# A change to a kernel

A Trainium2 kernel in raw Bass. Each change is traced through the code before it is run; then its result is given, and at the end why.

## The inputs

From the reference program:

~~~python
D_MODEL = 1024
BATCH = 1
SEQ = 1024
DEPTH = 1
CTX_LEN = 256
GRID_W = 64
D_MIX = D_MODEL
GLA_WIDTH = D_MIX // 2
CONV_WIDTH = D_MIX // 4
POOL_WIDTH = D_MIX - GLA_WIDTH - CONV_WIDTH
GLA_HEADS = 4
GLA_DV = GLA_WIDTH // GLA_HEADS
GLA_DK = GLA_DV // 2
GLA_KEY_WIDTH = GLA_HEADS * GLA_DK
GATE_RANK = 16
GATE_TAU = 16.0
CHUNK = 64
CONV_K = 3
CONV_HEADS = 4
POOL_WINDOWS = (2, 4, 8, 16)
POOL_GROUP = POOL_WIDTH // len(POOL_WINDOWS)
D_FF = 4 * D_MODEL
N_MOD = 6
EPS = 1e-6
Q_OFF = 0
K_OFF = Q_OFF + GLA_KEY_WIDTH
V_OFF = K_OFF + GLA_KEY_WIDTH
G_OFF = V_OFF + GLA_WIDTH
R_OFF = G_OFF + 2 * GATE_RANK
CB_OFF = R_OFF + GLA_WIDTH
CC_OFF = CB_OFF + CONV_WIDTH
CH_OFF = CC_OFF + CONV_WIDTH
P_OFF = CH_OFF + CONV_WIDTH
IN_COLS = P_OFF + POOL_WIDTH
kernel_name = 'hybrid_gla_conv_pool_dit_trunk'
_drawn_inputs = setup_inputs
def setup_inputs(seed: int = 0) -> dict:
    key = jax.random.key(seed)
    ks = jax.random.split(key, 20)
    f32 = jnp.float32
    nrm = lambda k, shape, s: jax.random.normal(k, shape, f32) * s
    return {
        'x': nrm(ks[0], (BATCH, SEQ, D_MODEL), 1.0),
        'c': nrm(ks[1], (BATCH, D_MODEL), 1.0),
        'ctx': nrm(ks[2], (BATCH, CTX_LEN, D_MODEL), 1.0),
        'c_ctx': nrm(ks[3], (D_MODEL,), 1.0),
        'w_mod': nrm(ks[4], (DEPTH, D_MODEL, N_MOD * D_MODEL), 0.5 * D_MODEL ** -0.5),
        'b_mod': nrm(ks[5], (DEPTH, N_MOD * D_MODEL), 0.02),
        'norm1_w': 1.0 + nrm(ks[6], (DEPTH, D_MODEL), 0.02),
        'norm2_w': 1.0 + nrm(ks[7], (DEPTH, D_MODEL), 0.02),
        'w_in': nrm(ks[8], (DEPTH, D_MODEL, IN_COLS), D_MODEL ** -0.5),
        'gla_gate_w': nrm(ks[9], (DEPTH, 2, GATE_RANK, GLA_KEY_WIDTH), GATE_RANK ** -0.5),
        'gla_gate_b': jax.random.uniform(ks[10], (DEPTH, 2, GLA_KEY_WIDTH), f32, 1.0, 5.0),
        'gla_norm_w': 1.0 + nrm(ks[11], (DEPTH, GLA_DV), 0.02),
        'conv_w': nrm(ks[12], (DEPTH, CONV_K, CONV_WIDTH), CONV_K ** -0.5),
        'pool_w': nrm(ks[13], (DEPTH, len(POOL_WINDOWS), POOL_GROUP, POOL_GROUP), POOL_GROUP ** -0.5),
        'pool_scale': 1.0 + nrm(ks[14], (DEPTH, POOL_WIDTH), 0.02),
        'w_out': nrm(ks[15], (DEPTH, D_MIX, D_MODEL), D_MIX ** -0.5),
        'w_mlp1': nrm(ks[16], (DEPTH, D_MODEL, D_FF), D_MODEL ** -0.5),
        'w_mlp2': nrm(ks[17], (DEPTH, D_FF, D_MODEL), D_FF ** -0.5),
        'final_norm_w': 1.0 + nrm(ks[18], (D_MODEL,), 0.02),
    }
def setup_inputs(seed=0):
    import zlib
    import numpy as np
    out = dict(_drawn_inputs(seed))
    spreads = {}
    factors = {'norm1_w': 6.302,
     'norm2_w': 41.263,
     'gla_gate_w': 2.749,
     'gla_norm_w': 64.0,
     'pool_scale': 64.0,
     'final_norm_w': 8.427,
     'ctx': 5.58,
     'c_ctx': 8.0,
     'gla_gate_b': 3.481}
    for name, (base, spread) in spreads.items():
        noise = np.random.default_rng([zlib.crc32(name.encode()), seed]).standard_normal(out[name].shape)
        drawn = base * np.exp(spread * noise) if base else spread * noise
        out[name] = __import__('jax').numpy.asarray(drawn.astype(out[name].dtype))
    for name, factor in factors.items():
        out[name] = (out[name] * factor).astype(out[name].dtype)
    return out
~~~

## The kernel

This version passes the check below. Parts that the changes do not touch are left out, as marked.

~~~python
from contextlib import ExitStack
import concourse.bass as bass
from concourse import mybir
F32 = mybir.dt.float32
F32R = mybir.dt.float32r
U8 = mybir.dt.uint8
U32 = mybir.dt.uint32
ALU = mybir.AluOpType
ACT = mybir.ActivationFunctionType
P = 128
D = 1024
KT = D // P
N = 1024
NC = 256
NA = N + NC
HALF = 512
HEADS, DK, DV = 4, 64, 128
CH = 64
NCH = N // CH
TT = N // P
SEG = 64
NSEG = N // SEG
PADW = SEG + 16
WINDOWS = (2, 4, 8, 16)
# ... lines 25 to 29 left out
KIB = 1024
# ... lines 31 to 45 left out
def put_all(first, step, *jobs):
    for n, job in enumerate(jobs):
        put((first + step * n) // KT, (first + step * n) % KT, *job)
for _h in range(HEADS):
    for _i, _s in enumerate((2, 5, 7)):
# ... lines 51 to 72 left out
    put(11, 5 + 2 * _i, "pl", 1, _i)
IN_GATES = ((0, 1), (2, 3, 4), (5, 6, 7), (8, 9, 10))
MOD_SLOT = {41 + 5 * _i // 2: 11 + _i for _i in range(21)}
for _g, _q in enumerate((27, 53, 73, 93)):
    put(_q // 8, _q % 8, "md", _g)
for _jobs in PLAN.values():
# ... lines 79 to 84 stand in the diff
OUT_DVE = 5
OUT_ORDER = (0, 1, 5, 2, 3, 6, 4, 7)
BANKED = ("vt", "kt", "kc", "cs", "u", "A", "ns", "pl", "md")
SMALL = [(_name, _j) for _j in range(KT // 2) for _name in ("rows", "turn")]
for _t in range(NPROJ):
    for _s in range(KT):
        SMALL += [job for job in PLAN.get((_t, _s), ()) if job[0] in BANKED]
S_OF = {job: s for s, job in enumerate(SMALL)}
COLS = {}
_at = 0
for _name, _w in (("cc", 2 * KT), ("bmod", 6 * KT), ("n1", KT), ("n2", KT), ("fw", KT), ("gb", 4),
                  ("gnw", 1), ("cw", 6), ("ps", 2), ("eps", 1), ("one", 1),
                  ("ident", P), ("ones", P), ("inv", 2 * SEG), ("maskf", P), ("maskb", P), ("pw", 2 * P)):
# ... lines 98 to 101 left out
def hybrid_trunk(nc, wstream, wg_in, wm1, wm2, xt, ct, small_in, gw_in, out):
    ctx = ExitStack()
    with ctx:
        cursor = [(nc.sbuf_base + 63) // 64 * 64]
        def at(name, shape, dt, offset):
            return nc.alloc_sbuf_tensor_at(name, shape, dt, offset=offset)
        def area(nbytes):
            start = cursor[0]
            cursor[0] += (nbytes + 31) // 32 * 32
            assert cursor[0] <= nc.sbuf_usable_end, cursor
            return start
        raw = at("raw", [P, 2, KT, P], F32, area(8 * KIB))
        w_hi = at("w_hi", [P, 2, KT, P], F32R, area(8 * KIB))
        w_lo = at("w_lo", [P, 2, KT, P], F32R, area(8 * KIB))
# ... lines 116 to 122 stand in the diff
            return small[0:rows, a:b]
        def one_col(name, i, rows=slice(0, P)):
            return small[rows, COLS[name][0] + i:COLS[name][0] + i + 1]
        ident, ones = col("ident"), col("ones")
        silu_c = at("silu_c", [P, 2 * KT], F32, area(64))
        csig = at("csig", [P, 2 * KT], F32, area(64))
        ab1 = at("ab1", [P, KT, 4], F32, area(KT * 16))
# ... lines 130 to 138 left out
        EARLY = area(4 * KIB)
        gw = at("gw", [P, HEADS, P], F32, EARLY)
        gw_parts = at("gw_parts", [P, HEADS, P], F32R, EARLY)
        gmask = at("gmask", [P, NA], U8, EARLY + 2 * KIB)
        a_f = at("a_f", [P, 4, P], F32, EARLY)
        a_b = at("a_b", [P, 4, P], F32, EARLY + 2 * KIB)
        VCT1 = area(2 * KIB)
        vct1 = at("vct1", [P, HEADS * DV], F32, VCT1)
        a_sum = at("a_sum", [P, 4, P], F32, VCT1)
        ZB = area(16 * KIB)
        ZC = area(16 * KIB)
        ZA = area(16 * KIB)
        ZD = area(8 * KIB)
        ZE = area(16 * KIB)
        ZT = area(16 * KIB)
        ZF = cursor[0]
        assert nc.sbuf_usable_end - ZF >= 18 * KIB, nc.sbuf_usable_end - ZF
        xs = at("xs", [P, KT, NA], F32, ZB)
# ... lines 157 to 163 stand in the diff
        vtok = at("vtok", [P, TT, HEADS * DV], F32, ZC)
        ku = at("ku", [P, HEADS, N], F32, ZA)
        t1 = at("t1", [P, NA], F32, ZD)
        ktok = at("ktok", [P, 2, TT, P], F32, ZD)
        vtmp = at("vtmp", [P, NA], F32, ZE)
        mbuf = at("mbuf", [P, 2, N], F32, ZE + 8 * KIB)
        vct0 = at("vct0", [P, HEADS * DV], F32, ZE + 5 * KIB)
        ypool = at("ypool", [P, 2, N], F32, ZE)
        yconv = at("yconv", [P, 2, N], F32, ZE + 8 * KIB)
        tst = at("tst", [P, 2, NCH, DV], F32, ZT)
        zsb = at("zsb", [P, NA], F32R, ZF)
        kctok = at("kctok", [P, HEADS, 2, P], F32, ZF)
        kuc = at("kuc", [P, HEADS, NC], F32, ZF + 9 * KIB)
        macc = at("macc", [P, N], F32, ZF + 5 * KIB)
        t2 = at("t2", [P, NA], F32, ZF + 13 * KIB)
        gw_hi = at("gw_hi", [P, HEADS, P], F32R, ZF + 13 * KIB)
        upad = at("upad", [P, NSEG, PADW], F32, ZF)
        cpad = at("cpad", [P, NSEG, PADW], F32, ZF + 13 * KIB)
        zpad = at("zpad", [P, NSEG, SEG + 2], F32, ZF)
        rsig = at("rsig", [P, N], F32, ZF + 5 * KIB)
        sqo = at("sqo", [P, N], F32, ZF + 10 * KIB)
        rso = at("rso", [P, N], F32, ZF + 14 * KIB)
        early_hi = at("early_hi", [P, 2, N], F32R, ZA)
        early_lo = at("early_lo", [P, 2, N], F32R, ZA + 8 * KIB)
        X = at("X", [P, KT, N], F32, ZB)
        h_hi = at("h_hi", [P, KT, N], F32R, ZA)
        h_lo = at("h_lo", [P, KT, N], F32R, ZA + 32 * KIB)
        ZG = ZA + 64 * KIB
        assert nc.sbuf_usable_end - ZG >= 10 * KIB
        sq2 = at("sq2", [P, N], F32, ZG)
        acc2 = at("acc2", [P, N], F32, ZG + 4 * KIB)
        rs2 = at("rs2", [P, N], F32, ZG)
        xg = at("xg", [P, KT, N], F32, ZA + 32 * KIB)
# ... lines 197 to 199 left out
        sm = ctx.enter_context(nc.psum_tensor("sm", [P, 2, HALF], F32))
        def sem(name):
            return ctx.enter_context(nc.semaphore(name))
# ... lines 203 to 209 left out
        wmod_loaded = [sem(f"wmod_loaded{j}") for j in range(KT // 2)]
# ... lines 211 to 219 left out
        hi_made = sem("hi_made")
        split_done = sem("split_done")
        tile_done = sem("tile_done")
        main_free = [sem("main_free0"), sem("main_free1")]
        ctx_free = [sem("ctx_free0"), sem("ctx_free1")]
        small_done = sem("small_done")
# ... lines 226 to 231 stand in the diff
        rs1_made = sem("rs1_made")
        x_scaled_pool = sem("x_scaled_pool")
        h1_made = sem("h1_made")
        h1_hi = sem("h1_hi")
        h1_lo = sem("h1_lo")
        gate_min = sem("gate_min")
# ... lines 238 to 278 left out
        def chain(eng, s):
            count = [0]
            def link(ins):
                count[0] += 1
                ins.then_inc(s, 1)
                eng.wait_ge(s, count[0])
            return link
# ... lines 286 to 289 left out
        def small_freed(s):
            return small_free[s % 2], s // 2 + 1
# ... lines 292 to 304 left out
            return (yconv[:, k - 4, :] if k < 6 else ypool[:, k - 6, :]), (lambda ap: ap)
        def mix_parts(k):
            n = MIX_ORDER.index(k)
            return (early_hi[:, n, :], early_lo[:, n, :]) if n < 2 else (a_hi[:, k, :], a_lo[:, k, :])
        block = ctx.enter_context(nc.Block())
        @block.sync
# ... lines 311 to 317 stand in the diff
                sp.dma_start(raw[:, t % 2, :, :].rearrange("p k c -> p (k c)"), wstream[t]).then_inc(raw_loaded[t % 2], 16)
            def load_mod(n):
# ... lines 320 to 334 stand in the diff
            for t in range(1, 4):
                load_tile(t)
            sp.wait_ge(h1_lo, KT)
            slot = {n: KT * (j + 1) + 1 for j, part in enumerate(IN_GATES) for n in part}
            slot.update({n: q for q, n in MOD_SLOT.items()})
# ... lines 340 to 343 left out
            sp.wait_ge(o_done, 2 * HEADS)
            sp.dma_start(X[:, 0:4, :], xt[0:4].rearrange("k p n -> p k n")).then_inc(x2_loaded[0], 16)
            load_tile(T_OUT + 2)
            sp.wait_ge(lo_made, KT)
            sp.dma_start(X[:, 4:8, :], xt[4:8].rearrange("k p n -> p k n")).then_inc(x2_loaded[1], 16)
            load_tile(T_OUT + 3)
            with sp.Fori(T_OUT // 2 + 2, NSTREAM // 2) as i:
                for b in range(2):
                    sp.wait_ge(split_done, i * 2 + (b - 1))
                    sp.dma_start(raw[:, b, :, :].rearrange("p k c -> p (k c)"),
                                 wstream[bass.ds(i * 2 + b, 1)].rearrange("a p c -> p (a c)")).then_inc(raw_loaded[b], 16)
            for half in range(2):
                cols = slice(half * HALF, (half + 1) * HALF)
                for k in OUT_ORDER:
                    if k < OUT_DVE:
                        sp.wait_ge(out_made, half * OUT_DVE + k + 1)
                    else:
                        sp.wait_ge(out_made_act, half * (KT - OUT_DVE) + k - OUT_DVE + 1)
                    sp.dma_start(out[k][:, cols], X[:, k, cols]).then_inc(out_stored, 16)
            sp.wait_ge(out_stored, 16 * 2 * KT)
# ... lines 364 to 369 stand in the diff
            pool.wait_ge(wg_loaded, 16)
            hi, lo = wg_parts[:, :, 0:2 * RANK], wg_parts[:, :, 2 * RANK:4 * RANK]
            link(pool.tensor_scalar(hi, wg[:, :, :], 1.0, None, ALU.mult))
            pool.tensor_tensor(lo, wg[:, :, :], hi.bitcast(F32), ALU.subtract).then_inc(wg_split, 1)
            def split(b, n, linked):
                pool.tensor_tensor(w_hi[:, b, :, :], raw[:, b, :, :], ones.unsqueeze(1).broadcast_to([P, KT, P]),
                                   ALU.mult).then_inc(linked, 1)
# ... lines 377 to 379 left out
            for t in range(NPROJ):
# ... lines 381 to 384 left out
                if PROJ[t] == "P0":
                    pool.wait_ge(small_done, S_OF[("cs", 1)] + 1)
# ... lines 387 to 390 left out
                if t >= 2 and PROJ[t - 2] in ("P0", "P1"):
# ... lines 392 to 396 left out
                    link(pool.tensor_tensor(y, y, small[:, a:a + SEG].unsqueeze(1).broadcast_to([P, NSEG, SEG]), ALU.mult))
# ... lines 398 to 401 left out
                if t == 0:
                    pool.wait_ge(rs1_made, 1)
                    for k in range(NORM1_DVE, KT):
                        pool.tensor_tensor(xs[:, k, :], xs[:, k, :], rs1[:, :], ALU.mult).then_inc(x_scaled_pool, 1)
# ... lines 406 to 419 left out
            def scale_blocks(half):
                cols = slice(half * HALF, (half + 1) * HALF)
                pool.wait_ge(rs2_made, half + 1)
                for k in H2_POOL[half]:
                    pool.wait_ge(xg_made, xg_count(k, half))
                    pool.tensor_tensor(xg[:, k, cols], xg[:, k, cols], rs2[:, cols], ALU.mult).then_inc(h2_scaled_pool, 1)
# ... lines 426 to 432 left out
            for half in range(2):
                cols = slice(half * HALF, (half + 1) * HALF)
                pool.wait_ge(rs3_made, half + 1)
                for k in range(OUT_DVE, KT):
                    pool.tensor_tensor(X[:, k, cols], X[:, k, cols], rs2[:, cols], ALU.mult).then_inc(out_scaled, 1)
        @block.tensor
        def _(pe):
# ... lines 440 to 443 left out
            def product(bank, slot, parts, order=range(KT), ready=None, after=None):
                for n, k in enumerate(order):
                    if ready is not None:
                        ready(n, k)
                    first, last = n == 0, n == KT - 1
# ... lines 449 to 453 left out
                    if after is not None and not last:
                        after(k)
                ins.then_inc(tile_done, 1)
            def half_product(bank, slot, parts, half, order=range(KT), ready=None, within=None):
                for n, k in enumerate(order):
# ... lines 459 to 468 left out
            def squares_summed(acc_made, nth, s_out, half):
                pe.wait_ge(acc_made, KT + half)
                cols = slice(half * HALF, (half + 1) * HALF)
                pe.matmul(sm[:, half, :], ones, acc2[:, cols], start=True, stop=False)
                pe.wait_ge(sq_last, 2 * nth + half + 1)
                pe.matmul(sm[:, half, :], ones, sq2[:, cols], start=False, stop=True).then_inc(s_out, 1)
            def context_product(m, w_h, w_l, rows):
                for k in range(KT):
                    for w, x, begin, end in ((w_h, c_hi, k == 0, False), (w_h, c_lo, False, False),
                                             (w_l, c_hi, False, k == KT - 1)):
                        ins = pe.matmul(ob[0:rows, (m % 2) * HALF:(m % 2) * HALF + NC], w(k), x[:, k, :],
                                        start=begin, stop=end)
                return ins
            def modulation_rows(j):
                s = S_OF[("rows", j)]
                if s >= 2:
# ... lines 485 to 492 stand in the diff
                if s >= 2:
# ... lines 494 to 506 stand in the diff
                    pe.matmul(main[:, 1, half * HALF:(half + 1) * HALF], ones, squares[:, half * HALF:(half + 1) * HALF],
# ... lines 508 to 513 stand in the diff
                pe.wait_ge(*small_freed(s - 2))
                return s % 2
            def v_to_tokens(h, i):
                b = begin_small(("vt", h, i))
                m = M_OF[f"V{h}"]
                pe.wait_ge(*main_freed(m))
                pe.wait_ge(*ctx_freed(m))
                for q in range(4 if i < 2 else 2):
                    ins = pe.transpose(sm[:, b, q * P:(q + 1) * P], vtmp[:, (4 * i + q) * P:(4 * i + q + 1) * P], ident)
                ins.then_inc(small_done, 1)
            def k_to_tokens(h, i):
                b = begin_small(("kt", h, i))
                pe.wait_ge(*main_freed(M_OF[f"K{h // 2}"]))
                for q in range(4):
                    ins = pe.transpose(sm[:, b, q * P:(q + 1) * P], ku[:, h, (4 * i + q) * P:(4 * i + q + 1) * P], ident)
                ins.then_inc(small_done, 1)
            def kc_to_tokens(p):
                b = begin_small(("kc", p))
                pe.wait_ge(*ctx_freed(M_OF[f"K{p}"]))
                for hh in range(2):
                    for q in range(2):
                        ins = pe.transpose(sm[:, b, (2 * hh + q) * P:(2 * hh + q + 1) * P],
                                           kuc[:, 2 * p + hh, q * P:(q + 1) * P], ident)
                ins.then_inc(small_done, 1)
            def context_state(p):
                b = begin_small(("cs", p))
                pe.wait_ge(*small_freed(S_OF[("kc", p)]))
                pe.wait_ge(*small_freed(S_OF[("vt", 3, 2)]))
                for hh in range(2):
                    h = 2 * p + hh
                    for q, v in enumerate((vct0, vct1)):
                        ins = pe.matmul(sm[:, b, hh * DV:(hh + 1) * DV], kctok[:, h, q, :], v[:, h * DV:(h + 1) * DV],
                                        start=(q == 0), stop=(q == 1))
                ins.then_inc(small_done, 1)
            def updates(h, n):
                b = begin_small(("u", h, n))
                for i in range(2):
                    pe.wait_ge(*small_freed(S_OF[("kt", h, i)]))
                    pe.wait_ge(*small_freed(S_OF[("vt", 3, i)]))
                rows = slice((n % 2) * CH, (n % 2 + 1) * CH)
# ... lines 554 to 556 left out
                ins.then_inc(small_done, 1)
            def scores(h, i, d):
                b = begin_small(("A", h, i, d))
                rows = slice(d * DK, (d + 1) * DK)
# ... lines 561 to 564 left out
                ins.then_inc(small_done, 1)
# ... lines 566 to 582 left out
            def head_sums(h, i):
                b = begin_small(("ns", h, i))
                pe.wait_ge(sqo_made, h + 1)
                pe.matmul(sm[:, b, :], ones, sqo[:, i * HALF:(i + 1) * HALF], start=True, stop=True).then_inc(small_done, 1)
            def pool_product(i, half):
# ... lines 588 to 591 left out
                pe.matmul(sm[:, b, :], small[:, a:a + P], ypool[:, i, half * HALF:(half + 1) * HALF],
                          start=True, stop=True).then_inc(small_done, 1)
            def mod_product(g):
# ... lines 595 to 598 left out
                ins.then_inc(small_done, 1)
            jobs = {"vt": v_to_tokens, "kt": k_to_tokens, "kc": kc_to_tokens, "cs": context_state, "u": updates,
                    "A": scores, "O": outputs, "ns": head_sums, "pl": pool_product, "md": mod_product}
            def gate_products(j):
# ... lines 603 to 610 left out
                pe.matmul(ob[:, (m % 2) * HALF:(m % 2) * HALF + NC], gw_parts[:, j, :], zsb[:, N:NA], start=True, stop=True)
# ... lines 612 to 615 left out
            def first_products(k):
                pe.wait_ge(h1_lo, k + 1)
                begin, end = k == 0, k == KT - 1
                def both(m, rows, w, x, c, b, e):
                    for half in range(2):
                        pe.matmul(main[rows, m, half * HALF:(half + 1) * HALF], w,
                                  x[:, k, half * HALF:(half + 1) * HALF], start=b, stop=e)
                    return pe.matmul(ob[rows, m * HALF:m * HALF + NC], w, c[:, k, :], start=b, stop=e)
                steps = [lambda: both(0, slice(0, 4 * RANK), wg_parts[:, k, :], a_hi, c_hi, begin, end),
                         lambda: both(0, slice(0, 2 * RANK), wg_parts[:, k, 0:2 * RANK], a_lo, c_lo, False, False)]
                for step in reversed(steps) if end else steps:
                    ins = step()
                if end:
                    ins.then_inc(tile_done, 1)
                for w, x, c, b, e in ((w_hi, a_hi, c_hi, begin, False), (w_hi, a_lo, c_lo, False, False),
                                      (w_lo, a_hi, c_hi, False, end)):
# ... lines 632 to 647 stand in the diff
                m = M_OF[name]
                pe.wait_ge(split_done, t + 1)
                if m <= M_OF["K1"]:
                    pe.wait_ge(*ctx_freed(m - 2))
                    context_product(m, lambda k: w_hi[:, t % 2, k, :], lambda k: w_lo[:, t % 2, k, :], P)
                pe.wait_ge(*main_freed(m - 2))
# ... lines 654 to 715 left out
        def _(act):
            act.preload_act_table_set("natural_log_exp_and_others")
            link = chain(act, act_chain)
            def rsqrt(dst, src, width, s_out, free=None):
                ins = act.activation(dst, src, ACT.Ln, bias=col("eps"), scale=1.0 / width)
                if free is None:
                    link(ins)
# ... lines 723 to 725 left out
                ins = act.activation(dst, dst, ACT.Exp, scale=-0.5)
                return ins if s_out is None else ins.then_inc(s_out, 1)
            act.wait_ge(small_in_done, 16)
            act.activation(csig[:, :], col("cc"), ACT.Exp, scale=-1.0).then_inc(c_exp, 1)
            act.wait_ge(ctx_loaded, 16)
            def copy_rows(j):
                s = S_OF[("rows", j)]
# ... lines 733 to 751 stand in the diff
                if k in (0, 2):
                    copy_rows(2 + k // 2)
                if k == 4:
                    act.wait_ge(gw_loaded, 16)
                    act.activation(gw_parts[0:64, :, :], gw[0:64, :, :], ACT.Copy)
                    act.activation(gw_parts[96:128, :, :], gw[96:128, :, :], ACT.Copy)
                    act.activation(gw_hi[64:96, :, :], gw[64:96, :, :], ACT.Copy).then_inc(gw_rounded, 1)
            def v_to_tokens(h, i):
                s = S_OF[("vt", h, i)]
                act.wait_ge(small_done, s + 1)
                if i < 2:
                    act.activation(vtok[:, 4 * i:4 * i + 4, h * DV:(h + 1) * DV],
                                   sm[:, s % 2, :].rearrange("p (t e) -> p t e", t=4), ACT.Copy).then_inc(small_free[s % 2], 1)
                else:
                    act.activation(vct0[:, h * DV:(h + 1) * DV], sm[:, s % 2, 0:DV], ACT.Copy)
                    act.activation(vct1[:, h * DV:(h + 1) * DV], sm[:, s % 2, DV:2 * DV], ACT.Copy).then_inc(small_free[s % 2], 1)
            def k_to_tokens(h, i):
                s = S_OF[("kt", h, i)]
                act.wait_ge(small_done, s + 1)
                act.activation(ktok[:, h % 2, 4 * i:4 * i + 4, :], sm[:, s % 2, :].rearrange("p (t e) -> p t e", t=4),
                               ACT.Copy).then_inc(small_free[s % 2], 1)
            def kc_to_tokens(p):
                s = S_OF[("kc", p)]
                act.wait_ge(small_done, s + 1)
                act.activation(kctok[:, 2 * p:2 * p + 2, :, :], sm[:, s % 2, :].rearrange("p (h q e) -> p h q e", h=2, q=2),
                               ACT.Copy).then_inc(small_free[s % 2], 1)
            def updates(h, n):
                s = S_OF[("u", h, n)]
                if n == 0:
                    act.wait_ge(*small_freed(S_OF[("cs", h // 2)]))
# ... lines 782 to 784 left out
                    act.activation(tst[DK:P, h % 2, NCH - 1, :], state[DK:P, h, :], ACT.Copy)
                act.wait_ge(small_done, s + 1)
                src = sm[:, s % 2, :].rearrange("p (q e) -> p q e", q=4)
                c = chunks_of(n)
                a, b = (0, 3) if c[-1] == NCH - 1 else (0, 4)
                act.activation(tst[0:DK, h % 2, c[a] + 1:c[b - 1] + 2:2, :], src[0:DK, a:b], ACT.Copy)
                a, b = (1, 4) if c[0] == 0 else (0, 4)
                act.activation(tst[DK:P, h % 2, c[a] - 1:c[b - 1]:2, :], src[DK:P, a:b], ACT.Copy).then_inc(small_free[s % 2], 1)
            def decay_states(h, i):
                act.wait_ge(states_made, 2 * (NCH - 1) * (h + 1))
                for n in range(8 * i, 8 * i + 8):
                    ins = act.activation(tst[:, h % 2, n, :], tst[:, h % 2, n, :], ACT.Copy, scale=decay[:, h, n:n + 1])
# ... lines 797 to 804 left out
            def head_sums(h, i):
                s = S_OF[("ns", h, i)]
                act.wait_ge(small_done, s + 1)
                half = slice(i * HALF, (i + 1) * HALF)
                rsqrt(rso[:, half], sm[:, s % 2, :], DV, rso_made, small_freed(s))
            def pool_product(i, half):
                s = S_OF[("pl", i, half)]
                act.wait_ge(small_done, s + 1)
                act.activation(ypool[:, i, half * HALF:(half + 1) * HALF], sm[:, s % 2, :], ACT.Copy,
                               scale=one_col("ps", i)).then_inc(small_free[s % 2], 1)
            jobs = {"vt": v_to_tokens, "kt": k_to_tokens, "kc": kc_to_tokens, "u": updates, "mx": decay_states, "O": outputs,
# ... lines 816 to 822 stand in the diff
                if h >= 1:
                    act.wait_ge(small_done, S_OF[("vt", h - 1, 2)] + 1)
                act.activation(vtmp[:, N:NA], ob[:, (m % 2) * HALF:(m % 2) * HALF + NC], ACT.Copy).then_inc(ctx_free[m % 2], 1)
                if h == 0:
                    act.wait_ge(z_copied, 1)
                    act.activation(zsb[64:96, :], zsb[0:32, :].bitcast(F32), ACT.Copy).then_inc(z_copied, 1)
                act.activation(vtmp[:, 0:N], main[:, m % 2, :], ACT.Copy).then_inc(main_free[m % 2], 1)
            def gates(j):
                m = M_OF[f"g{j}"]
                act.wait_ge(gate_min, j + 1)
                act.activation(t2[:, 0:N], main[:, m % 2, :], ACT.Abs, bias=one_col("gb", j)).then_inc(main_free[m % 2], 1)
                act.activation(t2[:, N:NA], ob[:, (m % 2) * HALF:(m % 2) * HALF + NC], ACT.Abs,
                               bias=one_col("gb", j)).then_inc(ctx_free[m % 2], 1)
                act.wait_ge(*main_freed(m))
                act.wait_ge(*ctx_freed(m))
                link(act.activation(t2[:, :], t2[:, :], ACT.Exp, scale=-1.0))
                act.activation(t2[:, :], t2[:, :], ACT.Ln, bias=col("one")).then_inc(gate_log, 1)
            def decays(j):
                act.wait_ge(gate_dif, j + 1)
                act.activation(decay[:, j, :], t2[:, CH - 1:N:CH], ACT.Exp, scale=1.0 / TAU)
                link(act.activation(qe[:, j, :], ku[:, j, :], ACT.Exp, scale=-1.0 / TAU))
                act.activation(ku[:, j, :], ku[:, j, :], ACT.Exp, scale=1.0 / TAU)
                act.activation(kuc[:, j, :], kuc[:, j, :], ACT.Exp, scale=1.0 / TAU).then_inc(gate_exp, 1)
            def after_p(i, m):
# ... lines 847 to 849 left out
                act.activation(upad[:, :, 9:9 + SEG], main[:, m % 2, :].rearrange("p (s t) -> p s t", t=SEG),
                               ACT.Copy).then_inc(main_free[m % 2], 1)
            def after_cc(i, m):
# ... lines 853 to 855 left out
                act.activation(zpad[:, :, 1:1 + SEG], main[:, m % 2, :].rearrange("p (s t) -> p s t", t=SEG),
                               ACT.Copy).then_inc(main_free[m % 2], 1)
            def after_r(h, m):
# ... lines 859 to 863 left out
                act.activation(rsig[:, :], rsig[:, :], ACT.Ln, bias=col("one")).then_inc(r_log, 1)
# ... lines 865 to 884 left out
            for n, k in enumerate(MIX_ORDER):
# ... lines 886 to 894 left out
                act.activation(shape(mix_parts(k)[0]), src, ACT.Copy).then_inc(mix_hi, 1)
            def residual_squares(m0, acc_made, sq_made, nth, sums_done, rs_made, between, after):
                def square(i, b):
# ... lines 898 to 901 left out
                    if nth == 0:
                        act.activation(xg[:, bass.ds(i * 2 + b, 1), :], xk, ACT.Copy,
                                       scale=gain2[:, bass.ds(i * 2 + b, 1)]).then_inc(xg_made, 1)
# ... lines 905 to 910 left out
                def scale_half(k, half):
                    if nth == 0:
                        cols = slice(half * HALF, (half + 1) * HALF)
                        act.activation(xg[:, k, cols], X[:, k, cols], ACT.Copy, scale=gain2[:, k:k + 1]).then_inc(xg_made, 1)
# ... lines 915 to 935 left out
            def high(half, k):
# ... lines 937 to 941 left out
                act.activation(h_hi[:, k, cols], xg[:, k, cols], ACT.Identity, bias=mods[:, 1, k:k + 1]).then_inc(hid_hi, 1)
# ... lines 943 to 965 left out
            def scale_out(half):
                cols = slice(half * HALF, (half + 1) * HALF)
                for k in range(OUT_DVE, KT):
                    act.wait_ge(out_scaled, half * (KT - OUT_DVE) + k - OUT_DVE + 1)
                    act.activation(X[:, k, cols], X[:, k, cols], ACT.Copy, scale=one_col("fw", k)).then_inc(out_made_act, 1)
            residual_squares(M_MLP + (2 * NFC - 1) * KT, acc3_made, sq3_made, 1, sums3_done, rs3_made,
                             lambda: scale_out(0), lambda: None)
            scale_out(1)
        @block.vector
        def _(dve):
            link = chain(dve, dve_chain)
            tt, ts, stt = dve.tensor_tensor, dve.tensor_scalar, dve.scalar_tensor_tensor
# ... lines 978 to 984 stand in the diff
                for q in range(2):
                    i = 2 * j + q
                    ts(ab1[:, i, 0:2], sm[:, s % 2, 4 * q:4 * q + 2], one_col("bmod", i), None, ALU.add)
                    ins = ts(ab1[:, i, 2:4], sm[:, s % 2, 4 * q + 2:4 * q + 4], one_col("bmod", KT + i), 1.0, ALU.add, ALU.add)
# ... lines 989 to 995 stand in the diff
                    ins = dve.tensor_copy(acc1[:, :], sq1[:, 0, :])
                else:
# ... lines 998 to 1028 stand in the diff
            dve.wait_ge(tile_done, 1)
            dve.tensor_copy(zsb[96:128, 0:N], main[32:64, 0, :])
            dve.tensor_copy(zsb[96:128, N:NA], ob[32:64, 0:NC])
            dve.wait_ge(z_copied, 1)
            tt(zsb[32:64, 0:N], main[0:32, 0, :], zsb[0:32, 0:N].bitcast(F32), ALU.subtract).then_inc(main_free[0], 1)
            tt(zsb[32:64, N:NA], ob[0:32, 0:NC], zsb[0:32, N:NA].bitcast(F32), ALU.subtract).then_inc(ctx_free[0], 1)
            def context_state(p):
                s = S_OF[("cs", p)]
                dve.wait_ge(small_done, s + 1)
                dve.tensor_copy(state[:, 2 * p:2 * p + 2, :], sm[:, s % 2, 0:2 * DV].rearrange("p (h e) -> p h e", h=2)).then_inc(small_free[s % 2], 1)
                dve.wait_ge(*small_freed(s))
            def chain_states(h, part):
                if part == 0:
                    for i in (2, 3):
                        dve.wait_ge(*small_freed(S_OF[("u", h, i)]))
                steps = (NCH - 1) // 3
                for q in range(steps * part, steps * (part + 1)):
                    for d, (c, step) in enumerate(((q, 1), (NCH - 1 - q, -1))):
                        rows = slice(d * DK, (d + 1) * DK)
# ... lines 1048 to 1050 left out
                        stt(out=tst[rows, h % 2, c + step, :], in0=tst[rows, h % 2, c, :], scalar=decay[rows, h, c:c + 1],
                            in1=tst[rows, h % 2, c + step, :], op0=ALU.mult, op1=ALU.add).then_inc(states_made, 1)
            def scores(h, i, d):
                s = S_OF[("A", h, i, d)]
                dve.wait_ge(small_done, s + 1)
                dve.wait_ge(masks_loaded, 16)
                dst, mask = ((a_f, "maskf"), (a_b, "maskb"))[d]
                dve.copy_predicated(dst[:, :, :], col(mask).bitcast(U32).unsqueeze(1).broadcast_to([P, 4, P]),
                                    sm[:, s % 2, :].rearrange("p (t q) -> p t q", t=4)).then_inc(small_free[s % 2], 1)
                dve.wait_ge(*small_freed(s))
                if d == 1:
                    if 2 * h + i >= 1:
                        dve.wait_ge(o_done, 2 * h + i)
                    tt(a_sum[:, :, :], a_f[:, :, :], a_b[:, :, :], ALU.add).then_inc(a_ready, 1)
                    dve.wait_ge(a_ready, 2 * h + i + 1)
            def head_sums(h, i):
                if i == 1:
                    dve.wait_ge(rso_made, 2 * (h + 1))
                    tt(y_gla(h), by_tile(ob[:, :]), by_tile(rso[:, :]), ALU.mult).then_inc(y_normed, 1)
                    dve.wait_ge(y_normed, h + 1)
            def mod_product(g):
                s = S_OF[("md", g)]
                dve.wait_ge(small_done, s + 1)
                a = COLS["bmod"][0] + (2 + g) * KT
                tt(mods[:, g, :], sm[:, s % 2, 0:KT], small[:, a:a + KT], ALU.add).then_inc(small_free[s % 2], 1)
# ... lines 1076 to 1079 left out
            def gates(j):
# ... lines 1081 to 1099 left out
                tt(kuc[b, j, :], t2[b, N:NA], t1[b, N:NA], ALU.subtract).then_inc(gate_dif, 1)
                dve.wait_ge(gate_dif, j + 1)
            def add_modulation(n):
                g, k = n // KT, n % KT
                dve.wait_ge(mbuf_loaded[n % 2], 16 * (n // 2 + 1))
                if k == 0:
                    if g >= 1:
                        dve.wait_ge(small_done, S_OF[("md", g - 1)] + 1)
# ... lines 1108 to 1129 left out
            def after_p(i, m):
# ... lines 1131 to 1139 left out
                for r in range(2):
                    rows, w = slice(64 * r, 64 * r + 64), WINDOWS[2 * i + r]
                    last = tt(y[rows], cpad[rows, :, 8 + w // 2:8 + w // 2 + SEG], cpad[rows, :, 8 - w // 2:8 - w // 2 + SEG],
                              ALU.subtract)
                last.then_inc(summed, 1)
            def after_ch(i, m):
                dve.wait_ge(*main_freed(M_OF[f"CC{i}"]))
                z = zpad[:, :, 1:1 + SEG]
                tt(z, z, main[:, m % 2, :].rearrange("p (s t) -> p s t", t=SEG), ALU.mult).then_inc(main_free[m % 2], 1)
# ... lines 1149 to 1154 left out
            def after_cb(i, m):
                tt(yconv[:, i, :], main[:, m % 2, :], yconv[:, i, :], ALU.mult).then_inc(main_free[m % 2], 1)
# ... lines 1157 to 1162 left out
            def gated(h):
                m = M_OF[f"R{h}"]
                dve.wait_ge(r_sig, h + 1)
                tt(rsig[:, :], main[:, m % 2, :], rsig[:, :], ALU.mult).then_inc(main_free[m % 2], 1)
                dve.wait_ge(*main_freed(m))
                stt(out=y_gla(h), in0=y_gla(h), scalar=col("gnw"), in1=by_tile(rsig[:, :]), op0=ALU.mult,
                    op1=ALU.mult).then_inc(y_gated, 1)
            def low_mix(n):
# ... lines 1171 to 1173 left out
                tt(shape(lo), src, shape(hi.bitcast(F32)), ALU.subtract).then_inc(lo_made, 1)
# ... lines 1175 to 1196 left out
            def residual(m0, g, acc_made, sq_made, nth, between, after):
                dve.memset(acc2[:, :], 0.0).then_inc(acc_made, 1)
                dve.wait_ge(acc_made, 1)
                def add(i, b):
                    dve.wait_ge(tile_done, i * 2 + (m0 + b + 1))
                    xk = X[:, bass.ds(i * 2 + b, 1), :]
                    stt(out=xk, in0=main[:, 1 - b:2 - b, :], scalar=mods[:, g, bass.ds(i * 2 + b, 1)], in1=xk,
                        op0=ALU.mult, op1=ALU.add).then_inc(main_free[1 - b], 1)
                    dve.wait_ge(sq_made, i * 2 + (b + 1))
                    tt(acc2[:, :], acc2[:, :], sq2[:, :], ALU.add).then_inc(acc_made, 1)
# ... lines 1207 to 1210 left out
                def add_half(k, half, s_out):
                    cols = slice(half * HALF, (half + 1) * HALF)
                    stt(out=X[:, k, cols], in0=main[:, (k + 1) % 2, cols], scalar=mods[:, g, k:k + 1], in1=X[:, k, cols],
                        op0=ALU.mult, op1=ALU.add).then_inc(s_out, 1)
                def sum_half(half):
                    cols = slice(half * HALF, (half + 1) * HALF)
                    dve.wait_ge(sq_made, KT - 1 + half)
                    tt(acc2[:, cols], acc2[:, cols], sq2[:, cols], ALU.add).then_inc(acc_made, 1)
# ... lines 1219 to 1232 left out
            def scale(half, k):
                cols = slice(half * HALF, (half + 1) * HALF)
                dve.wait_ge(xg_made, xg_count(k, half))
                tt(xg[:, k, cols], xg[:, k, cols], rs2[:, cols], ALU.mult).then_inc(h2_scaled, 1)
            def low(half, n):
# ... lines 1238 to 1240 left out
                stt(out=h_lo[:, k, cols], in0=xg[:, k, cols], scalar=mods[:, 1, k:k + 1],
                    in1=h_hi[:, k, cols].bitcast(F32), op0=ALU.add, op1=ALU.subtract).then_inc(lo_made, 1)
# ... lines 1243 to 1265 left out
            def hidden(c):
                with dve.Fori(0, KT // 2) as j:
                    for b in range(2):
                        dve.wait_ge(hid_hi, j * 2 + (c * KT + (2 * KT + b + 1)))
                        r = relu[:, b:b + 1, :]
                        tt(r, r, r, ALU.mult).then_inc(hid_sq, 1)
# ... lines 1272 to 1274 left out
            with dve.Fori(0, NFC - 1) as c:
                hidden(c)
                with dve.Fori(0, KT // 2) as j:
                    for b in range(2):
                        dve.wait_ge(tile_done, j * 2 + c * (2 * KT) + (M_MLP + KT + b + 1))
                        xk = X[:, bass.ds(j * 2 + b, 1), :]
                        stt(out=xk, in0=main[:, 1 - b:2 - b, :], scalar=mods[:, 3, bass.ds(j * 2 + b, 1)], in1=xk,
                            op0=ALU.mult, op1=ALU.add).then_inc(main_free[1 - b], 1)
            hidden(NFC - 1)
            dve.wait_ge(lo_made, LO_HID + NFC * KT)
            def scale_out(half):
                cols = slice(half * HALF, (half + 1) * HALF)
                dve.wait_ge(rs3_made, half + 1)
                for k in range(OUT_DVE):
                    stt(out=X[:, k, cols], in0=X[:, k, cols], scalar=one_col("fw", k), in1=rs2[:, cols], op0=ALU.mult,
                        op1=ALU.mult).then_inc(out_made, 1)
            residual(M_MLP + (2 * NFC - 1) * KT, 3, acc3_made, sq3_made, 1, lambda: None, lambda: scale_out(0))
            scale_out(1)
def kernel(**inputs):
# ... lines 1294 to 1302 left out
    at = {}
# ... lines 1304 to 1307 left out
        at[name] = start
# ... lines 1309 to 1315 left out
    wm1 = w_mod[:, :2 * D].reshape(KT, P, 2, KT // 2, 2, P).transpose(3, 1, 0, 4, 2, 5).reshape(KT // 2, P, 4 * KT * P)
# ... lines 1317 to 1358 left out
~~~

## The check

Each version is built for the chip and then run in the instruction-level simulator with its race detector on. The run must end, and the outputs must be finite and agree with the reference within bounds. A version can fail by a data race, a semaphore race, a deadlock, NaN or inf, wrong values, a read of memory that it has not written, or a refusal by the build. The simulator fills memory that was never written with NaN and refuses most reads of bytes that still belong to an earlier tile.

## Change 1, to the kernel above

~~~diff
--- before.py
+++ after.py
@@ -79,6 +79,8 @@
     _jobs.sort(key=lambda job: (job[0] != "O"))
 MIX_ORDER = [0, 1, 6, 7, 4, 2, 3, 5]
 NORM1_DVE = 5
+GROUPS = 3
+ROWS = 32 * GROUPS
 H_ORDER = (4, 5, 6, 7, 0, 1, 2, 3)
 H2_POOL = ((6,), (6, 0, 3))
 H2_DVE = tuple(tuple(k for k in H_ORDER if k not in H2_POOL[half]) for half in range(2))
@@ -116,7 +118,7 @@
         HA = area(64 * KIB)
         a_hi = at("a_hi", [P, KT, N], F32R, HA)
         a_lo = at("a_lo", [P, KT, N], F32R, HA + 32 * KIB)
-        wmod = at("wmod", [P, KT // 2, KT, HALF], F32, HA)
+        wmod = [at(f"wmod{j}", [P, KT, HALF], F32, HA + place * KIB) for j, place in enumerate((0, 32, 16, 48))]
         small = at("small", [P, NSMALL], F32, area(NSMALL * 4))
         def col(name, rows=P):
             a, b = COLS[name]
@@ -157,7 +159,9 @@
         sq1 = at("sq1", [P, 2, NA], F32, ZA + 8 * KIB)
         acc1 = at("acc1", [P, NA], F32, ZA + 28 * KIB)
         rs1 = at("rs1", [P, NA], F32, ZF)
-        mrow = at("mrow", [2, 2, HALF], F32, ZF + 5 * KIB)
+        mrow = at("mrow", [ROWS, 2, HALF], F32, ZF + 5 * KIB)
+        silu_wide = at("silu_wide", [P, KT, 32], F32, ZE + 9 * KIB)
+        fold = at("fold", [P, 2], F32, ZE + 10 * KIB)
         c_hi = at("c_hi", [P, KT, NC], F32R, ZT)
         c_lo = at("c_lo", [P, KT, NC], F32R, ZT + 8 * KIB)
         qe = at("qe", [P, HEADS, N], F32, ZB)
@@ -226,6 +230,9 @@
         small_free = [sem("small_free0"), sem("small_free1")]
         c_exp = sem("c_exp")
         c_ready = sem("c_ready")
+        wide_cleared = sem("wide_cleared")
+        x_scaled = sem("x_scaled")
+        ab_made = sem("ab_made")
         sq1_made = sem("sq1_made")
         acc1_made = sem("acc1_made")
         sums1_done = sem("sums1_done")
@@ -311,7 +318,7 @@
         def _(sp):
             sp.dma_start(small[:, 0:NFIRST], small_in[:, 0:NFIRST]).then_inc(small_in_done, 16)
             def load_wmod(j):
-                sp.dma_start(wmod[:, j, :, :].rearrange("p k c -> p (k c)"), wm1[j]).then_inc(wmod_loaded[j], 16)
+                sp.dma_start(wmod[j][:, :, :].rearrange("p k c -> p (k c)"), wm1[j]).then_inc(wmod_loaded[j], 16)
             def load_tile(t):
                 if t >= 2:
                     sp.wait_ge(split_done, t - 1)
@@ -320,15 +327,14 @@
                 if n >= 2:
                     sp.wait_ge(mod_taken, n - 1)
                 sp.dma_start(mbuf[:, n % 2, :], wm2[n // KT, n % KT]).then_inc(mbuf_loaded[n % 2], 16)
-            load_wmod(0)
             sp.dma_start(xs[:, :, N:NA], ct).then_inc(ctx_loaded, 16)
             for k in range(KT):
                 sp.dma_start(xs[:, k, 0:N], xt[k]).then_inc(x_loaded[k], 16)
-                if k == 2:
-                    load_wmod(1)
-            load_wmod(2)
+            load_wmod(0)
             sp.dma_start(wg[:, :, :].rearrange("p k c -> p (k c)"), wg_in).then_inc(wg_loaded, 16)
             load_tile(0)
+            load_wmod(1)
+            load_wmod(2)
             load_wmod(3)
             sp.dma_start(gw[:, :, :].rearrange("r h c -> r (h c)"), gw_in).then_inc(gw_loaded, 16)
             sp.dma_start(small[:, NFIRST:NSMALL], small_in[:, NFIRST:NSMALL]).then_inc(masks_loaded, 16)
@@ -364,6 +370,7 @@
         @block.gpsimd
         def _(pool):
             link = chain(pool, pool_chain)
+            pool.memset(silu_wide[:, :, :], 0.0).then_inc(wide_cleared, 1)
             pool.wait_ge(small_in_done, 16)
             link(pool.memset(gmask[:, :], 1))
             pool.memset(gmask[:, 0:N + 1:CH], 0).then_inc(masks_made, 1)
@@ -485,8 +492,9 @@
                     pe.wait_ge(*small_freed(s - 2))
                 pe.wait_ge(wmod_loaded[j], 16)
                 for k in range(KT):
-                    ins = pe.matmul(sm[0:2, s % 2, :], silu_c[:, 2 * k:2 * k + 2], wmod[:, j, k, :],
-                                    start=(k == 0), stop=(k == KT - 1))
+                    g = k % GROUPS
+                    ins = pe.matmul(sm[32 * g:32 * g + 32, s % 2, :], silu_wide[:, k, :], wmod[j][:, k, :],
+                                    start=(k < GROUPS), stop=(k >= KT - GROUPS))
                 ins.then_inc(small_done, 1)
             def modulation_turned(j):
                 s = S_OF[("turn", j)]
@@ -494,13 +502,11 @@
                     pe.wait_ge(*small_freed(s - 2))
                 pe.wait_ge(*small_freed(S_OF[("rows", j)]))
                 for q in range(4):
-                    ins = pe.transpose(sm[:, s % 2, 2 * q:2 * q + 2], mrow[:, j % 2, q * P:(q + 1) * P], ident[0:2, 0:2])
+                    ins = pe.matmul(sm[:, s % 2, 2 * q:2 * q + 2], mrow[:, j % 2, q * P:(q + 1) * P], fold[0:ROWS, :],
+                                    start=True, stop=True)
                 ins.then_inc(small_done, 1)
             pe.wait_ge(c_ready, 1)
             pe.wait_ge(small_in_done, 16)
-            modulation_rows(0)
-            modulation_turned(0)
-            modulation_rows(1)
             for squares, ready, n in ((acc1, acc1_made, KT - 1), (sq1[:, (KT - 1) % 2, :], sq1_made, KT)):
                 pe.wait_ge(ready, n)
                 for half in range(2):
@@ -508,6 +514,9 @@
                               start=(n < KT), stop=(n == KT))
                 ins = pe.matmul(ob[:, HALF:HALF + NC], ones, squares[:, N:NA], start=(n < KT), stop=(n == KT))
             ins.then_inc(sums1_done, 1)
+            modulation_rows(0)
+            modulation_turned(0)
+            modulation_rows(1)
             modulation_turned(1)
             def begin_small(job):
                 s = S_OF[job]
@@ -632,16 +641,15 @@
                     ins = both(1, slice(0, P), w[:, 0, k, :], x, c, b, e)
                 if end:
                     ins.then_inc(tile_done, 1)
-            modulation_rows(2)
             pe.wait_ge(wg_split, 1)
             pe.wait_ge(split_done, 1)
             first_products(0)
+            modulation_rows(2)
             modulation_turned(2)
+            first_products(1)
             modulation_rows(3)
-            first_products(1)
-            first_products(2)
             modulation_turned(3)
-            for k in range(3, KT):
+            for k in range(2, KT):
                 first_products(k)
             gate_products(0)
             for t, name in enumerate(PROJ[1:], 1):
@@ -733,19 +741,26 @@
                 act.wait_ge(small_done, s + 1)
                 if j >= 2:
                     act.wait_ge(small_done, S_OF[("turn", j - 2)] + 1)
-                act.activation(mrow[:, j % 2, :], sm[0:2, s % 2, :], ACT.Copy).then_inc(small_free[s % 2], 1)
+                act.activation(mrow[:, j % 2, :], sm[0:ROWS, s % 2, :], ACT.Copy).then_inc(small_free[s % 2], 1)
             for k in range(KT):
                 act.wait_ge(x_loaded[k], 16)
                 if k >= 2:
                     act.wait_ge(acc1_made, k - 1)
                 act.activation(sq1[:, k % 2, :], xs[:, k, :], ACT.Square).then_inc(sq1_made, 1)
-                if k == 2:
-                    copy_rows(0)
-            copy_rows(1)
             act.wait_ge(sums1_done, 1)
             rsqrt(rs1[:, 0:N], main[:, 1, :], D, None)
             rsqrt(rs1[:, N:NA], ob[:, HALF:HALF + NC], D, rs1_made)
+            copy_rows(0)
+            copy_rows(1)
             for k in range(KT):
+                if k < NORM1_DVE:
+                    act.wait_ge(x_scaled, k + 1)
+                else:
+                    act.wait_ge(x_scaled_pool, k - NORM1_DVE + 1)
+                act.wait_ge(ab_made, k // 2 + 1)
+                act.activation(xs[:, k, 0:N], xs[:, k, 0:N], ACT.Identity, bias=ab1[:, k, 0:1], scale=ab1[:, k, 2:3])
+                act.activation(xs[:, k, N:NA], xs[:, k, N:NA], ACT.Identity, bias=ab1[:, k, 1:2],
+                               scale=ab1[:, k, 3:4]).then_inc(h1_made, 1)
                 act.wait_ge(h1_made, k + 1)
                 act.activation(a_hi[:, k, :], xs[:, k, 0:N], ACT.Copy)
                 act.activation(c_hi[:, k, :], xs[:, k, N:NA], ACT.Copy).then_inc(h1_hi, 1)
@@ -816,7 +831,6 @@
                     "ns": head_sums, "pl": pool_product}
             def after_g():
                 act.wait_ge(tile_done, 1)
-                act.wait_ge(h1_made, KT)
                 act.activation(zsb[0:32, 0:N], main[0:32, 0, :], ACT.Copy)
                 act.activation(zsb[0:32, N:NA], ob[0:32, 0:NC], ACT.Copy).then_inc(z_copied, 1)
             def after_v(h, m):
@@ -978,7 +992,12 @@
             dve.wait_ge(c_exp, 1)
             link(ts(csig[:, :], csig[:, :], 1.0, None, ALU.add))
             link(dve.reciprocal(csig[:, :], csig[:, :]))
-            tt(silu_c[:, :], csig[:, :], col("cc"), ALU.mult).then_inc(c_ready, 1)
+            tt(silu_c[:, :], csig[:, :], col("cc"), ALU.mult)
+            dve.wait_ge(wide_cleared, 1)
+            tt(silu_wide[:, :, 0:2], csig[:, :].rearrange("p (k v) -> p k v", v=2),
+               col("cc").rearrange("p (k v) -> p k v", v=2), ALU.mult)
+            link(tt(fold[:, :], ident[:, 0:2], ident[:, 32:34], ALU.add))
+            tt(fold[:, :], fold[:, :], ident[:, 64:66], ALU.add).then_inc(c_ready, 1)
             def modulation(j):
                 s = S_OF[("turn", j)]
                 dve.wait_ge(small_done, s + 1)
@@ -989,7 +1008,7 @@
                 ins.then_inc(small_free[s % 2], 1)
                 dve.wait_ge(*small_freed(s))
                 ts(ab1[:, 2 * j, 2:4], ab1[:, 2 * j, 2:4], one_col("n1", 2 * j), None, ALU.mult)
-                link(ts(ab1[:, 2 * j + 1, 2:4], ab1[:, 2 * j + 1, 2:4], one_col("n1", 2 * j + 1), None, ALU.mult))
+                ts(ab1[:, 2 * j + 1, 2:4], ab1[:, 2 * j + 1, 2:4], one_col("n1", 2 * j + 1), None, ALU.mult).then_inc(ab_made, 1)
             for k in range(KT - 1):
                 dve.wait_ge(sq1_made, k + 1)
                 if k == 0:
@@ -998,31 +1017,31 @@
                     ins = tt(acc1[:, :], acc1[:, :], sq1[:, k % 2, :], ALU.add)
                 ins.then_inc(acc1_made, 1)
                 dve.wait_ge(acc1_made, k + 1)
-                if k == 3:
-                    modulation(0)
             def low1(k):
                 dve.wait_ge(h1_hi, k + 1)
-                dve.wait_ge(small_done, S_OF[("rows", 2 + k // 4)] + 1)
+                if k >= KT // 2:
+                    dve.wait_ge(small_done, S_OF[("rows", 3)] + 1)
                 tt(a_lo[:, k, :], xs[:, k, 0:N], a_hi[:, k, :].bitcast(F32), ALU.subtract)
                 tt(c_lo[:, k, :], xs[:, k, N:NA], c_hi[:, k, :].bitcast(F32), ALU.subtract).then_inc(h1_lo, 1)
+            dve.wait_ge(rs1_made, 1)
+            def scale1(k):
+                tt(xs[:, k, :], xs[:, k, :], rs1[:, :], ALU.mult).then_inc(x_scaled, 1)
+            scale1(0)
+            scale1(1)
+            modulation(0)
+            scale1(2)
+            low1(0)
+            scale1(3)
             modulation(1)
-            dve.wait_ge(rs1_made, 1)
-            last = tt(xs[:, 0, :], xs[:, 0, :], rs1[:, :], ALU.mult)
-            for j in range(KT):
-                if j < NORM1_DVE:
-                    link(last)
-                else:
-                    dve.wait_ge(x_scaled_pool, j - NORM1_DVE + 1)
-                if j in (2, 5):
-                    modulation(2 + j // 4)
-                ts(xs[:, j, N:NA], xs[:, j, N:NA], ab1[:, j, 3:4], ab1[:, j, 1:2], ALU.mult, ALU.add)
-                ts(xs[:, j, 0:N], xs[:, j, 0:N], ab1[:, j, 2:3], ab1[:, j, 0:1], ALU.mult, ALU.add).then_inc(h1_made, 1)
-                if j >= 2:
-                    low1(j - 1)
-                if j < NORM1_DVE - 1:
-                    last = tt(xs[:, j + 1, :], xs[:, j + 1, :], rs1[:, :], ALU.mult)
-                if j == 0:
-                    low1(0)
+            low1(1)
+            scale1(4)
+            low1(2)
+            modulation(2)
+            low1(3)
+            low1(4)
+            modulation(3)
+            low1(5)
+            low1(6)
             dve.wait_ge(gw_rounded, 1)
             tt(gw_parts[64:96, :, :], gw[64:96, :, :], gw_hi[64:96, :, :].bitcast(F32), ALU.subtract).then_inc(gw_split, 1)
             low1(KT - 1)
~~~

### Trace

Step 1, hunks in order.
- `GROUPS = 3`, `ROWS = 96` are new constants.
- `wmod` becomes four 16 KiB tensors at HA+0, +32, +16, +48 KiB for j=0..3.
- `mrow` grows to 96 partitions. New: `silu_wide` at ZE+9 KiB and `fold` at ZE+10 KiB.
- New semaphores `wide_cleared`, `x_scaled`, `ab_made`.
- The SP load order changes: `ct`, the x tiles, wmod0, `wg`, tile 0, wmod1..3.
- Pool gains a memset of `silu_wide`.
- PE: `modulation_rows` writes three quadrants of `sm`, `modulation_turned` becomes a matmul with `fold`, and the modulation calls move.
- ACT: `copy_rows` copies 96 rows, the calls move, ACT applies the affine to `xs` and increments `h1_made`; `after_g` loses `wait_ge(h1_made, KT)`.
- DVE: builds `silu_wide` and `fold`, `modulation` increments `ab_made`, and the normalisation loop is unrolled by hand.

Step 2, addresses. `xs` is 8·1280·4 = 40 KiB from ZB, so it ends at ZA+8 KiB. `sq1` takes ZA+8..18 KiB. With ZE = ZA+24 KiB, `acc1` is ZE+4..9 KiB. `silu_wide` is 8·32·4 = 1 KiB, at ZE+9..10, and `fold` is 8 bytes behind it. Both touch only the later `mbuf` (ZE+8..16). `mrow` fills ZF+5..9 KiB, between `rs1` and `kuc`; only later tensors such as `macc` share it. Does an `mbuf` load overtake a PE read? SP waits `h1_lo` for KT, and DVE runs `modulation(3)`, which waits for turn 3, before the last `low1`. All reads of both tensors are then finished.

Step 3, first writers. Pool clears `silu_wide` and increments `wide_cleared`; DVE waits for it, then writes columns 0:2. `csig` is linked before that. `fold` is linked between its two adds, and the second carries `c_ready`, which PE waits for. DVE reads `ident` after `c_exp`, which ACT issues after `small_in_done`. Is `ident` in that first load? `NFIRST` is not printed, but PE uses `ones`, which stands after `ident` in COLS, with only `small_in_done` waited. The silu product is still written to `silu_c` for the later user.

Step 4, the three groups. k=0,3,6 go to partitions 0..31, k=1,4,7 to 32..63, k=2,5 to 64..95. `start` is true for k=0,1,2, the first of each; `stop` for k=5,6,7, the last of each. Do the starts clear each other? The Trainium skill's PSUM page states that clearing covers the bank in only the quadrants written, and that groups in different quadrants are independent. Starts at 0, 32, 64 are legal column tiles. The increment is on k=7, and matmuls complete in program order per the TensorE page. Every row of 0..95 is written: columns 2..31 of the weights are zero and `wmod` is finite, so those rows are zero.

Step 5, the fold. `fold[p,v]` is 1 for p = v, 32+v, 64+v. The product of `mrow` [96,128] and `fold` [96,2] gives [128,2], the sum of three partials. Does a start for q=1 damage q=0? It clears bits, not data, and no group adds later. Columns 2q:2q+2 match what `modulation` reads.

Step 6, small slots. rows j has s=2j in bank 0, turn j has s=2j+1 in bank 1. PE issue order stays rows0, turn0, rows1, turn1, rows2, turn2, rows3, turn3, so `small_done` keeps its numbers 1..8.

Step 7, is there a cycle? PE sums squares first, needing ACT squares and DVE adds, neither of which now waits on modulation. ACT makes `rs1`, then `copy_rows(0)` at small_done 1 and `copy_rows(1)` at 3; rows1 needs only copy 0. DVE does scale 0, 1, then `modulation(0)` at small_done 2, which frees turn1. ACT k=0 needs x_scaled 1 and ab_made 1, giving h1_hi 1; DVE `low1(0)` gives h1_lo 1. PE `first_products(0)` runs, then rows2; ACT's `copy_rows(2)` waits small_done 5 after k=0 and gets it.

Step 8, the middle trips. turn2 needs `modulation(1)`, which needs turn1, already issued. ACT k=1 has x_scaled 2; `low1(1)` gives h1_lo 2 for `first_products(1)`. ACT k=2 needs x_scaled 3 and ab_made 2, both made before `low1(2)` blocks. Rows3 needs copy 2 only; ACT `copy_rows(3)` gets small_done 7. turn3 needs `modulation(2)`, which follows `low1(2)` and turn2. k=3 needs x_scaled 4, ab_made 2.

Step 9, the last trips. k=4 needs x_scaled 5 and ab_made 3, before `low1(4)`. `modulation(3)` needs turn3, which does not need `low1(4)` or later. k=5 needs x_scaled_pool 1 and ab_made 3; k=6,7 need ab_made 4. Pool scales on `rs1_made` alone as printed; the lines before that in its t=0 trip are left out. No cycle appears in the printed waits.

Step 10, `wmod` under `a_hi`/`a_lo`. `a_hi[0..3]` cover wmod0: ACT waited on rows0. `a_hi[4..7]` cover wmod2: `copy_rows(2)` came at k=0. `a_lo[0..3]` cover wmod1: `h1_hi` follows `copy_rows(1)`. `a_lo[4..7]` cover wmod3: `low1` for k>=4 waits rows3. DMA writes are ordered by `wmod_loaded` before PE's reads.

Step 11, `ab1` and `xs`. Does ACT see all four columns of both i? The adds precede the `small_free` wait and both `n1` multiplies precede or carry `ab_made` on the strict-FIFO VectorE. Indices 0/2 for x and 1/3 for context match the removed DVE lines. ACT waits `h1_made` k+1 before copying, and DVE subtracts after `h1_hi`. Identity with pointer bias and scale is legal per the ScalarE page.

Step 12, removed waits. The `after_g` wait guarded `rs1` beneath `zsb`. ACT itself has waited x_scaled 5 and x_scaled_pool 3, so every `rs1` reader is done; DVE inherits this through h1_hi 8. The `link` dropped in `modulation` protected only DVE readers of `ab1`, and those are gone. `mrow` reuse at j>=2 still waits for turn j-2.

Step 13, weighing. No fault follows from the printed lines. The riskiest access is the overwrite of `wmod` by `a_hi` and `a_lo`; `copy_rows(0)`, `copy_rows(1)` before the loop and the rows3 wait in `low1` close it. Residual risk lies in the builder's handling of column-tiled fp32 groups and in unseen Pool lines. The forecast is a pass.

Verdict before the run: it passes the check (chance of passing: 87 in 100).

### Result

The version passed the check.

## Why change 1 passed

A near version failed with a data race:

~~~text
RaceCondition: Single-core race (core 0)
WRITE(a_lo_53) without proper synchronization with prior op WRITE(wmod_54) that updates wmod_loaded2 to 16, but this WRITE only waited on wmod_loaded2 >= 0. The prior op is SDMA packets on HWDGE queue of SP (qSPDynamicHW) engines 0,1,2,3,4,5,6,7,8,9,10,11,12,13,14,15 (#14 on engine 0).
Prior Instruction I-132 :  SP DMACopy out=[dt.float32@wmod_54_set+8192:[[16384, 128], [1, 4096]]] in=[dt.float32@wm1_set+1048576:[[4096, 128], [1, 4096]]] queue=qSPDynamicHW mode=Copy oob_is_err=True cce_op=AluOpType.bypass single_packet=False ant_dge_precooked=True  update:S[wmod_loaded2]+=16
[cut]
~~~

From that version to this one:

~~~diff
--- before.py
+++ after.py
@@ -119,5 +119,5 @@
         a_hi = at("a_hi", [P, KT, N], F32R, HA)
         a_lo = at("a_lo", [P, KT, N], F32R, HA + 32 * KIB)
-        wmod = at("wmod", [P, KT // 2, KT, HALF], F32, HA)
+        wmod = [at(f"wmod{j}", [P, KT, HALF], F32, HA + place * KIB) for j, place in enumerate((0, 32, 16, 48))]
         small = at("small", [P, NSMALL], F32, area(NSMALL * 4))
         def col(name, rows=P):
@@ -319,5 +319,5 @@
             sp.dma_start(small[:, 0:NFIRST], small_in[:, 0:NFIRST]).then_inc(small_in_done, 16)
             def load_wmod(j):
-                sp.dma_start(wmod[:, j, :, :].rearrange("p k c -> p (k c)"), wm1[j]).then_inc(wmod_loaded[j], 16)
+                sp.dma_start(wmod[j][:, :, :].rearrange("p k c -> p (k c)"), wm1[j]).then_inc(wmod_loaded[j], 16)
             def load_tile(t):
                 if t >= 2:
@@ -494,5 +494,5 @@
                 for k in range(KT):
                     g = k % GROUPS
-                    ins = pe.matmul(sm[32 * g:32 * g + 32, s % 2, :], silu_wide[:, k, :], wmod[:, j, k, :],
+                    ins = pe.matmul(sm[32 * g:32 * g + 32, s % 2, :], silu_wide[:, k, :], wmod[j][:, k, :],
                                     start=(k < GROUPS), stop=(k >= KT - GROUPS))
                 ins.then_inc(small_done, 1)
@@ -1020,4 +1020,6 @@
             def low1(k):
                 dve.wait_ge(h1_hi, k + 1)
+                if k >= KT // 2:
+                    dve.wait_ge(small_done, S_OF[("rows", 3)] + 1)
                 tt(a_lo[:, k, :], xs[:, k, 0:N], a_hi[:, k, :].bitcast(F32), ALU.subtract)
                 tt(c_lo[:, k, :], xs[:, k, N:NA], c_hi[:, k, :].bitcast(F32), ALU.subtract).then_inc(h1_lo, 1)
~~~

The easiest place to break is the 64 KiB at HA, where `wmod` lies under `a_hi` and `a_lo`. Each `k` slice is 4 KiB, so `(0, 32, 16, 48)` puts weights 0 under `a_hi[0..3]`, 1 under `a_lo[0..3]`, 2 under `a_hi[4..7]` and 3 under `a_lo[4..7]`. ACT runs `copy_rows(0)` and `copy_rows(1)` before its loop, so PE has read weights 0 and 1 before `a_hi` is written or `h1_hi` lets `low1(0)` start. `copy_rows(2)` follows k=0, well before `a_hi[4]`. For `a_lo[4]`, `if k >= KT // 2:` adds a wait for rows 3, at `small_done` 7.

The near version kept one tensor in order of `j`. The message's write at element 8192 is 32768 bytes, which is weights 2 under `a_lo[0..3]`. Its `a_lo` write "only waited on wmod_loaded2 >= 0": `low1(0)` (likely the writer) had nothing behind it that needed load 2, and `modulation_rows(2)` stands after `first_products(0)`, which itself needs `low1(0)`. Moving weights 1 there removes that pair. The rows 3 wait names the order for the last quarter, but by the code it was already there: ACT runs `copy_rows(3)` after k=2, and `low1(4)` waits for `h1_hi` 5, which comes later. The message reports nothing on that quarter, and the new placement without the wait is not run. The deciding rule comes from the message: a write over a DMA's destination must be ordered after that load completes. PE's read must also come first, by the code.

On a chip. No chip run of this version is shown, and a pass in the simulator leaves that open.

The trace in hindsight. Step 10 decided it: it mapped all four weight blocks and named the ordering of each, and step 13 chose the same place as riskiest. Step 13's list of what closes it is not exact: it leaves out `copy_rows(2)`, which orders `a_hi[4..7]` after rows 2, and the rows 3 wait repeats an order that `copy_rows(3)` and `h1_hi` already give. Step 2 has one false phrase: "Both touch only the later `mbuf` (ZE+8..16)". `yconv` also lies at `ZE + 8 * KIB`, and `h_lo` and `xg`, from ZA+32 KiB, cover those bytes too. All are later, so the conclusion stands. Step 9's Pool order rests on left-out lines, and step 3's reach of `NFIRST` is inferred from the use of `ones`. The result settles both for this check, along with the builder's acceptance of the column-tiled fp32 groups.

To carry over. When products that read staged weights are moved later and the weights share bytes with the results, map each block to the slice that overwrites it, and find for each the wait that puts both its load and its last read first.
